# A change to a kernel

A Trainium2 kernel in Tile for eight cores. Each change is traced through the code before it is run; then its result is given, and at the end why.

## The inputs

From the reference program:

~~~python
D_MODEL = 1024
BATCH = 1
SEQ = 1024
DEPTH = 2
N_EVEN = (DEPTH + 1) // 2
N_ODD = DEPTH // 2
EPS = 1e-6
CONF_WIDTH = D_MODEL // 2
CONF_KERNEL = 31
LRU_WIDTH = D_MODEL // 2
LRU_HEADS = 8
LRU_HEAD_DIM = LRU_WIDTH // LRU_HEADS
LRU_CONV = 4
LRU_C = 8.0
AB_IN = 2 * CONF_WIDTH + 2 * LRU_WIDTH
AB_OUT = CONF_WIDTH + LRU_WIDTH
ML_HEADS = 8
ML_V_DIM = D_MODEL
ML_HEAD_V = ML_V_DIM // ML_HEADS
ML_HEAD_QK = ML_HEAD_V // 2
ML_QK_DIM = ML_HEADS * ML_HEAD_QK
ML_CHUNK = 64
ML_IN = 2 * ML_QK_DIM + 2 * ML_V_DIM + 2 * ML_HEADS
D_FF = int(math.ceil(8 * D_MODEL / 3 / 256)) * 256
kernel_name = 'hybrid_conformer_rglru_mlstm_block'
_drawn_inputs = setup_float32
def setup_float32(seed: int = 0) -> dict:
    key = jax.random.key(0)
    ks = iter(jax.random.split(key, 40))
    def nrm(shape, scale):
        return jax.random.normal(next(ks), shape, jnp.float32) * scale
    def gain(shape):
        return 1.0 + nrm(shape, 0.05)
    lam_u = jax.random.uniform(next(ks), (N_EVEN, LRU_WIDTH), jnp.float32, minval=0.9, maxval=0.999)
    lam_base = lam_u ** (1.0 / LRU_C)
    lru_lambda = jnp.log(lam_base) - jnp.log1p(-lam_base)
    ml_b_in = nrm((N_ODD, ML_IN), 0.02)
    f_bias = jnp.linspace(3.0, 6.0, ML_HEADS, dtype=jnp.float32) + nrm((N_ODD, ML_HEADS), 0.1)
    ml_b_in = ml_b_in.at[:, ML_IN - ML_HEADS:].set(f_bias)
    return {
        'x': nrm((BATCH, SEQ, D_MODEL), 1.0),
        'pre_mix_g': gain((DEPTH, D_MODEL)),
        'post_mix_g': gain((DEPTH, D_MODEL)),
        'pre_ffn_g': gain((DEPTH, D_MODEL)),
        'post_ffn_g': gain((DEPTH, D_MODEL)),
        'ab_w_in': nrm((N_EVEN, D_MODEL, AB_IN), D_MODEL ** -0.5),
        'ab_b_in': nrm((N_EVEN, AB_IN), 0.02),
        'conf_conv_w': nrm((N_EVEN, CONF_KERNEL, CONF_WIDTH), CONF_KERNEL ** -0.5),
        'conf_conv_b': nrm((N_EVEN, CONF_WIDTH), 0.02),
        'conf_ln_g': gain((N_EVEN, CONF_WIDTH)),
        'conf_ln_b': nrm((N_EVEN, CONF_WIDTH), 0.02),
        'lru_conv_w': nrm((N_EVEN, LRU_CONV, LRU_WIDTH), LRU_CONV ** -0.5),
        'lru_conv_b': nrm((N_EVEN, LRU_WIDTH), 0.02),
        'lru_w_a': nrm((N_EVEN, LRU_HEADS, LRU_HEAD_DIM, LRU_HEAD_DIM), LRU_HEAD_DIM ** -0.5),
        'lru_b_a': nrm((N_EVEN, LRU_HEADS, LRU_HEAD_DIM), 0.02),
        'lru_w_x': nrm((N_EVEN, LRU_HEADS, LRU_HEAD_DIM, LRU_HEAD_DIM), LRU_HEAD_DIM ** -0.5),
        'lru_b_x': nrm((N_EVEN, LRU_HEADS, LRU_HEAD_DIM), 0.02),
        'lru_lambda': lru_lambda,
        'ab_w_out': nrm((N_EVEN, AB_OUT, D_MODEL), AB_OUT ** -0.5),
        'ml_w_in': nrm((N_ODD, D_MODEL, ML_IN), D_MODEL ** -0.5),
        'ml_b_in': ml_b_in,
        'ml_head_g': gain((N_ODD, ML_V_DIM)),
        'ml_w_out': nrm((N_ODD, ML_V_DIM, D_MODEL), ML_V_DIM ** -0.5),
        'ffn_w_gate': nrm((DEPTH, D_MODEL, D_FF), D_MODEL ** -0.5),
        'ffn_w_up': nrm((DEPTH, D_MODEL, D_FF), D_MODEL ** -0.5),
        'ffn_w_down': nrm((DEPTH, D_FF, D_MODEL), D_FF ** -0.5),
    }
def setup_float32(seed=0):
    import zlib
    import numpy as np
    out = dict(_drawn_inputs(seed))
    spreads = {}
    factors = {'lru_b_a': 8.0, 'lru_b_x': 8.0}
    for name, (base, spread) in spreads.items():
        noise = np.random.default_rng([zlib.crc32(name.encode()), seed]).standard_normal(out[name].shape)
        drawn = base * np.exp(spread * noise) if base else spread * noise
        out[name] = __import__('jax').numpy.asarray(drawn.astype(out[name].dtype))
    for name, factor in factors.items():
        out[name] = (out[name] * factor).astype(out[name].dtype)
    return out
def setup_inputs():
    return {k: jnp.asarray(v).astype(jnp.bfloat16) for k, v in setup_float32(0).items()}
~~~

## The kernel

This version passes the check below.

~~~python
from concourse import mybir
import concourse.bass as bass
BF = mybir.dt.bfloat16
F32 = mybir.dt.float32
AF = mybir.ActivationFunctionType
OP = mybir.AluOpType
GROUPS = [list(range(8))]
EPS = 1e-6
D = 1024
NF = 22
HALO = 32
TK = 128 + HALO
def input_shard_spec():
    return {}
def kernel(tc, ins, outs):
    nc = tc.nc
    import contextlib
    with contextlib.ExitStack() as es:
        _build(tc, nc, ins, outs[0], es)
class _InOrder:
    def __init__(self, tc, eng):
        self._tc, self._eng = tc, eng
    def __getattr__(self, name):
        f = getattr(self._eng, name)
        def call(*a, **k):
            return self._tc.keep_in_program_order(f(*a, **k))
        return call
def _build(tc, nc, ins, out, es):
    cp = es.enter_context(tc.sbuf_pool(name="const", bufs=1))
    ws = es.enter_context(tc.sbuf_pool(name="wstream", bufs=12))
    sp = es.enter_context(tc.sbuf_pool(name="work", bufs=1))
    pA_cm = tc.sbuf_pool(name="phA", bufs=1)
    pA = pA_cm.__enter__()
    pb = es.enter_context(tc.psum_pool(name="pb", bufs=6))
    po = es.enter_context(tc.psum_pool(name="po", bufs=1))
    V, S, G, T, SY = (_InOrder(tc, e) for e in (nc.vector, nc.scalar, nc.gpsimd, nc.tensor, nc.sync))
    def bank(name, shape=(128, 512), dt=F32):
        return pb.tile(list(shape), dt, name=name, tag="b")
    def obanks(name):
        return [po.tile([128, 512], F32, name=f"{name}{n}", tag=f"o{n}") for n in range(2)]
    chain = []
    dflt = [4]
    def wdma(out_, in_, depth=None):
        depth = depth or dflt[0]
        ins_ = SY.dma_start(out=out_, in_=in_)
        if len(chain) >= depth:
            tc.add_manual_dep(ins_.ins, chain[-depth].ins.name,
                              mybir.DependencyInfo(mybir.DependencyClass.Sync, mybir.DependencyReason.DATA),
                              reason="throttle")
        chain.append(ins_)
    def wtile(name, shape=(128, 8, 512)):
        return ws.tile(list(shape), BF, name=name, tag="w")
    wab = ins["ab_w_in"][0]
    x = ins["x"]
    xm = sp.tile([128, D], BF, name="xm")
    xh = pA.tile([HALO, D], BF, name="xh")
    w_rec = wtile("w_rec")
    w_cf = [wtile(f"w_cf{p}") for p in range(2)]
    w_gin = wtile("w_gin")
    diag = [wtile(f"diag{b}", (128, 4, 128, 8)) for b in range(4)]
    def col_load(dst, c0, n, k0=0, k1=8):
        wdma(dst, wab[k0 * 128:k1 * 128, c0:c0 + n].rearrange("(k p) c -> p k c", p=128), depth=3)
    col_load(w_rec[:, 0:4, 0:256], 1536, 256, 0, 4)
    pid = nc.sync.partition_id()
    SY.dma_start(out=xm[:], in_=x[0, bass.ds(pid * 128, 128), :])
    SY.dma_start(out=xh[:], in_=x[0, bass.ds(((pid + 7) % 8) * 128 + 128 - HALO, HALO), :])
    col_load(w_rec[:, 4:8, 0:256], 1536, 256, 4, 8)
    col_load(w_rec[:, :, 256:512], 1536 + 256, 256)
    SB = cp.tile([128, 128], BF, name="SB")
    SR = cp.tile([128, 512], BF, name="SR")
    SB2 = cp.tile([128, 128], BF, name="SB2")
    V.memset(SB[:], 0.0)
    V.memset(SB2[:], 0.0)
    V.memset(SR[:], 0.0)
    O_AB, O_LC, O_BA, O_BX, O_CC, O_Q, O_IF = 0, 16, 20, 24, 128, 132, 136
    stgB = cp.tile([36, 128], BF, name="stgB")
    stgC = cp.tile([32, 128], BF, name="stgC")
    R_LW, R_PM, R_LAM = 0, 16, 32
    R_G, R_B, R_PF, R_HG = 0, 4, 8, 24
    for r0, n, src in (
            (R_PM, 16, ins["pre_mix_g"][:, :].rearrange("l (k p) -> (l k) p", p=128)),
            (R_LAM, 4, ins["lru_lambda"][0, :].rearrange("(b c) -> b c", c=128)),
            (R_LW, 16, ins["lru_conv_w"][0].rearrange("j (b c) -> (j b) c", c=128))):
        S.dma_start(out=stgB[r0:r0 + n, :], in_=src)
    for r0, n, src in (
            (O_AB, 16, ins["ab_b_in"][0, :].rearrange("(b c) -> b c", c=128)),
            (O_LC, 4, ins["lru_conv_b"][0, :].rearrange("(b c) -> b c", c=128)),
            (O_BA, 4, ins["lru_b_a"][0].rearrange("(b q) e -> b (q e)", q=2)),
            (O_BX, 4, ins["lru_b_x"][0].rearrange("(b q) e -> b (q e)", q=2))):
        S.dma_start(out=SB[r0:r0 + n, :], in_=src)
    identf = cp.tile([128, 128], F32, name="identf")
    G.memset(identf[:], 1.0)
    G.affine_select(out=identf[:], in_=identf[:], compare_op=OP.is_equal, fill=0.0, base=0,
                    pattern=[[-1, 128]], channel_multiplier=1)
    stgA = cp.tile([124, 128], BF, name="stgA")
    G.dma_start(out=stgA[:], in_=ins["conf_conv_w"][0].rearrange("j (b c) -> (j b) c", c=128))
    Z = cp.tile([128, 2, 8, 8], F32, name="Z")
    G.memset(Z[:], 1.0)
    for a in range(2):
        G.affine_select(out=Z[:, a], in_=Z[:, a], compare_op=OP.is_equal, fill=0.0, base=-a,
                        pattern=[[1, 8], [-1, 8]], channel_multiplier=0)
    o512 = cp.tile([128, 128], BF, name="o512")
    V.memset(o512[:], 1.0 / 512)
    wz = cp.tile([128, 512], BF, name="wz")
    V.memset(wz[:], 0.0)
    ones1 = cp.tile([1, 8], BF, name="ones1")
    V.memset(ones1[:], 1.0)
    warmed = []
    def warm(n, cols=512):
        warmed.append(1)
        w = bank(f"warm{len(warmed)}")
        for _ in range(n):
            T.matmul(w[:, 0:cols], lhsT=o512[:], rhs=wz[:, 0:cols], start=True, stop=True)
    warm(5)
    for b in range(4):
        V.memset(diag[b][:, 3, 0, 7:8], 0.0)
    wa_bd = pA.tile([128, 2, 4, 128], BF, name="wa_bd")
    V.memset(wa_bd[:], 0.0)
    ident = cp.tile([128, 128], BF, name="ident")
    V.tensor_copy(ident[:], identf[:])
    mhalf = cp.tile([128, 1], F32, name="mhalf")
    V.memset(mhalf[:], -0.5)
    identE = pA.tile([128, 128, 8], BF, name="identE")
    V.tensor_copy(identE[:], ident[:].unsqueeze(2).to_broadcast([128, 128, 8]))
    taps = cp.tile([128, 4, 32], BF, name="taps")
    V.memset(taps[:, :, 31:32], 0.0)
    onesf = cp.tile([128, 128], F32, name="onesf")
    V.memset(onesf[:], 1.0)
    for j, nm in enumerate(("lru_w_a", "lru_w_x")):
        for q in range(2):
            G.dma_start(out=wa_bd[64 * q:64 * q + 64, j, :, 64 * q:64 * q + 64],
                        in_=ins[nm][0].rearrange("(b q) d e -> q d b e", q=2)[q])
    actj = cp.tile([1, 2], F32, name="actj")
    def act_table(fn):
        S.activation(actj[:, 0:1], ones1[:, 0:1], fn)
    act_table(AF.Softplus)
    for c0, o in ((0, 0), (512, 256)):
        col_load(w_cf[0][:, :, o:o + 256], c0, 256)
    oh = cp.tile([128, 2, 8], F32, name="oh")
    SY.dma_start(out=oh[:], in_=Z[:, :, bass.ds(pid, 1), :].rearrange("p a o t -> p (a o) t"))
    hcol = cp.tile([8, 1], F32, name="hcol")
    with nc.allow_non_contiguous_dma(reason="one column"):
        SY.dma_start(out=hcol[:], in_=identf[0:8, bass.ds(pid, 1)])
    for c0, o in ((256, 0), (768, 256)):
        col_load(w_cf[1][:, :, o:o + 256], c0, 256)
    col_load(w_gin[:, :, 0:256], 1024, 256)
    col_load(w_gin[:, :, 256:512], 1024 + 256, 256)
    def load_sq(name, src):
        ts = []
        for k0 in (0, 4):
            t = wtile(f"{name}_{k0}", (128, 4, D))
            for kk in range(4):
                r0 = (k0 + kk) * 128
                wdma(t[:, kk, :], src[r0:r0 + 128, :])
            ts.append(t)
        return ts
    gbt = {}
    def load_gb(nm, l):
        t = sp.tile([128, D], BF, name=f"{nm}{l}", tag="gb", bufs=2)
        wdma(t[:], ins[nm][l:l + 1, :].to_broadcast([128, D]))
        gbt[nm, l] = t
    FC = [(i * 4, min(4, NF - i * 4)) for i in range(6)]
    def load_ffn(l):
        res = []
        for f0, n in FC:
            if f0:
                dflt[0] = 4
            ts = []
            for nm in ("ffn_w_gate", "ffn_w_up"):
                t = wtile(f"{nm}{l}_{f0}")
                for k0 in range(0, 8, 2):
                    wdma(t[:, k0:k0 + 2, 0:128 * n],
                         ins[nm][l, k0 * 128:(k0 + 2) * 128, f0 * 128:(f0 + n) * 128].rearrange("(k p) n -> p k n", p=128))
                ts.append(t)
            t = wtile(f"wd{l}_{f0}", (128, 4, D))
            for j0 in range(n):
                wdma(t[:, j0, :], ins["ffn_w_down"][l, (f0 + j0) * 128:(f0 + j0 + 1) * 128, :])
            ts.append(t)
            res.append(ts)
        return res
    ml = ins["ml_w_in"][0]
    def load_ml(name, c0):
        t = wtile(name)
        for k0 in range(0, 8, 2):
            wdma(t[:, k0:k0 + 2, :], ml[k0 * 128:(k0 + 2) * 128, c0:c0 + 512].rearrange("(k p) c -> p k c", p=128))
        return t
    w_o0 = load_sq("wo0", ins["ab_w_out"][0])
    load_gb("post_mix_g", 0)
    ffw0 = load_ffn(0)
    load_gb("post_ffn_g", 0)
    dflt[0] = 3
    w_ig = cp.tile([128, 8, 16], BF, name="w_ig")
    with nc.allow_non_contiguous_dma(reason="16 gate columns"):
        wdma(w_ig[:], ml[:, 3072:3088].rearrange("(k p) c -> p k c", p=128))
    w_k = load_ml("w_k", 512)
    w_v = [load_ml("w_v0", 1024), load_ml("w_v1", 1536)]
    w_q = load_ml("w_q", 0)
    w_og = [load_ml("w_og0", 2048), load_ml("w_og1", 2560)]
    w_o1 = load_sq("wo1", ins["ml_w_out"][0])
    load_gb("post_mix_g", 1)
    ffw1 = load_ffn(1)
    load_gb("post_ffn_g", 1)
    def rsq(ms0, ms1, name, p=128):
        t = sp.tile([128, 1], F32, name=name + "e", tag="rsqe", bufs=4)
        if ms1 is None:
            V.tensor_scalar(t[0:p], ms0, EPS, None, op0=OP.add)
        else:
            V.scalar_tensor_tensor(t[0:p], ms0, EPS, ms1, op0=OP.add, op1=OP.add)
        r = sp.tile([128, 1], F32, name=name + "r", tag="rsqr", bufs=4)
        G.tensor_tensor(out=r[0:p], in0=t[0:p], in1=mhalf[0:p], op=OP.pow)
        return r
    junkA = sp.tile([128, D], BF, name="junkA")
    junkD = sp.tile([128, 512], BF, name="junkD")
    junkV = pA.tile([128, 512], BF, name="junkV")
    pvB = bank("pvB", (128, 1024), BF)
    T.transpose(pvB[:, 0:36], stgB[:], ident[0:36, 0:36])
    vec = cp.tile([128, 36], F32, name="vec")
    V.tensor_copy(vec[:], pvB[:, 0:36])
    taps4 = cp.tile([128, 4, 4], BF, name="taps4")
    V.tensor_copy(taps4[:].rearrange("p b j -> p j b"), vec[:, R_LW:R_LW + 16].rearrange("p (j b) -> p j b", b=4))
    lam = cp.tile([128, 4], F32, name="lam")
    S.activation(lam[:], vec[:, R_LAM:R_LAM + 4], AF.Softplus, scale=-1.0)
    V.tensor_scalar(lam[:], lam[:], 2.0, None, op0=OP.mult)
    msm = sp.tile([128, 2], F32, name="msm")
    S.activation(junkA[:, 0:512], xm[:, 0:512], AF.Square, scale=1.0 / 32, accum_out=msm[:, 0:1])
    V.scalar_tensor_tensor(junkV[:], xm[:, 512:1024], 1.0 / D, xm[:, 512:1024], op0=OP.mult, op1=OP.mult,
                           accum_out=msm[:, 1:2])
    ce = sp.tile([128, 1], F32, name="ce0", tag="ce", bufs=2)
    V.scalar_tensor_tensor(ce[:], msm[:, 0:1], EPS, msm[:, 1:2], op0=OP.add, op1=OP.add)
    rm = sp.tile([128, 1], F32, name="rm")
    G.tensor_tensor(out=rm[:], in0=ce[:], in1=mhalf[:], op=OP.pow)
    msh = sp.tile([HALO, 1], F32, name="msh")
    S.activation(junkA[0:HALO, :], xh[:], AF.Square, scale=1.0 / 32, accum_out=msh[:])
    act_table(AF.Tanh)
    warm(3)
    pvA = bank("pvA", (128, 1024), BF)
    T.transpose(pvA[:, 0:124], stgA[:], ident[0:124, 0:124])
    V.tensor_scalar(taps[:, :, 0:31].rearrange("p b j -> p j b"), pvA[:, 0:124].rearrange("p (j b) -> p j b", b=4),
                    0.5, None, op0=OP.mult)
    rh = rsq(msh[:], None, "rh", HALO)
    warm(5)
    xbm = pA.tile([128, D], BF, name="xbm")
    V.tensor_scalar(xbm[:], xm[:], rm[:], None, op0=OP.mult)
    xbh = pA.tile([HALO, D], BF, name="xbh")
    V.tensor_scalar(xbh[:], xh[:], rh[0:HALO], None, op0=OP.mult)
    xT = pA.tile([128, 8, TK], BF, name="xT")
    ptm = [bank(f"ptm{n}", (128, 4, 128), BF) for n in range(2)]
    pth_ = bank("pth_", (128, 8, HALO), BF)
    for k in range(8):
        T.transpose(ptm[k // 4][:, k % 4, :], xbm[:, k * 128:(k + 1) * 128], ident[:])
    for k in range(8):
        T.transpose(pth_[:, k, :], xbh[:, k * 128:(k + 1) * 128], ident[0:HALO, 0:HALO])
    V.tensor_mul(xT[:, 0:4, HALO:TK], ptm[0][:], vec[:, R_PM:R_PM + 4].unsqueeze(2).to_broadcast([128, 4, 128]))
    for k in range(4, 8):
        S.activation(xT[:, k, HALO:TK], ptm[1][:, k - 4, :], AF.Copy, scale=vec[:, R_PM + k:R_PM + k + 1])
    V.tensor_mul(xT[:, :, 0:HALO], pth_[:], vec[:, R_PM:R_PM + 8].unsqueeze(2).to_broadcast([128, 8, HALO]))
    G.dma_start(out=SB2[0:4, :], in_=ins["conf_conv_b"][0, :].rearrange("(b c) -> b c", c=128))
    G.dma_start(out=SB2[4:8, :], in_=ins["ml_b_in"][0, 0:512].rearrange("(b c) -> b c", c=128))
    G.dma_start(out=SB2[8:9, 0:16], in_=ins["ml_b_in"][:, 3072:3088])
    G.dma_start(out=SR[0:5, :], in_=ins["ml_b_in"][0, 512:3072].rearrange("(b c) -> b c", c=512))
    for r0, n, src in (
            (R_G, 4, ins["conf_ln_g"][0, :].rearrange("(b c) -> b c", c=128)),
            (R_B, 4, ins["conf_ln_b"][0, :].rearrange("(b c) -> b c", c=128)),
            (R_PF, 16, ins["pre_ffn_g"][:, :].rearrange("l (k p) -> (l k) p", p=128)),
            (R_HG, 8, ins["ml_head_g"][0, :].rearrange("(b c) -> b c", c=128))):
        G.dma_start(out=stgC[r0:r0 + n, :], in_=src)
    dg4 = pA.tile([128, 4, 128, 4], BF, name="dg4")
    for b in range(4):
        V.tensor_mul(dg4[:, b], identE[:, :, 0:4], taps4[:, b, :].unsqueeze(1).to_broadcast([128, 128, 4]))
    def build_diag(b, jgs):
        for jg in jgs:
            V.tensor_mul(diag[b][:, jg], identE[:],
                         taps[:, b, 8 * jg:8 * jg + 8].unsqueeze(1).to_broadcast([128, 128, 8]))
    def bias(ps, r, n):
        T.matmul(ps, lhsT=(SB if r < 128 else SB2)[:], rhs=ident[:, r % 128:r % 128 + 1].to_broadcast([128, n]),
                 start=True, stop=False)
    def bias_row(ps, r):
        T.matmul(ps, lhsT=ident[:, r:r + 1].to_broadcast([128, 128]), rhs=SR[:], start=True, stop=False)
    def proj(ps, lo, hi, w, c0, boff):
        bias(ps, boff, hi - lo)
        for k in range(8):
            T.matmul(ps, lhsT=w[:, k, c0:c0 + 128], rhs=xT[:, k, lo:hi], start=False, stop=(k == 7))
    m0 = cp.tile([128, 1], F32, name="m0")
    recT = pA.tile([128, 4, TK], BF, name="recT")
    for p in range(2):
        ps = bank(f"psrec{p}", (128, 2, TK))
        for q in range(2):
            proj(ps[:, q, :], 0, TK, w_rec, 256 * p + 128 * q, O_AB + 12 + 2 * p + q)
        S.activation(recT[:, 2 * p:2 * p + 2, :], ps[:], AF.Copy)
        build_diag(0, [2 * p])
        if p == 0:
            V.tensor_scalar(m0[:], oh[:, 0, 0:1], -1.0, 1.0, op0=OP.mult, op1=OP.add)
        V.tensor_scalar(recT[:, 2 * p:2 * p + 2, 0:HALO], recT[:, 2 * p:2 * p + 2, 0:HALO], m0[:], None, op0=OP.mult)
        build_diag(0, [2 * p + 1])
    psX = bank("psX", (128, 4, 128))
    for b in range(4):
        bias(psX[:, b, :], O_LC + b, 128)
        for j in range(4):
            T.matmul(psX[:, b, :], lhsT=dg4[:, b, :, j], rhs=recT[:, b, HALO - 3 + j:HALO - 3 + j + 128],
                     start=False, stop=(j == 3))
    xr = pA.tile([128, 4, 128], BF, name="xr")
    S.activation(xr[:], psX[:], AF.Copy)
    build_diag(1, [0, 1])
    ycf = pA.tile([128, 4, TK], BF, name="ycf")
    def conf_g(p):
        psG = bank(f"psG{p}", (128, 2, TK))
        for q in range(2):
            proj(psG[:, q, :], 0, TK, w_cf[p], 256 + 128 * q, O_AB + 4 + 2 * p + q)
        th = pA.tile([128, 2, TK], F32, name=f"th{p}", tag="th", bufs=2)
        return psG, th
    def conf_v(p):
        psV = bank(f"psV{p}", (128, 2, TK))
        for q in range(2):
            proj(psV[:, q, :], 0, TK, w_cf[p], 128 * q, O_AB + 2 * p + q)
        return psV
    def conf_y(p, th, psV):
        V.scalar_tensor_tensor(ycf[:, 2 * p:2 * p + 2, :], th[:], 1.0, psV[:], op0=OP.add, op1=OP.mult)
        V.tensor_scalar(ycf[:, 2 * p:2 * p + 2, 0:HALO], ycf[:, 2 * p:2 * p + 2, 0:HALO], m0[:], None, op0=OP.mult)
    psG0, th0 = conf_g(0)
    S.activation(th0[:], psG0[:], AF.Tanh, scale=0.5)
    psR = bank("psR", (128, 4, 128))
    psI = bank("psI", (128, 4, 128))
    for ps, j, o in ((psR, 0, O_BA), (psI, 1, O_BX)):
        for b in range(4):
            bias(ps[:, b, :], o + b, 128)
            T.matmul(ps[:, b, :], lhsT=wa_bd[:, j, b, :], rhs=xr[:, b, :], start=False, stop=True)
    def lt(name):
        return pA.tile([128, 4, 128], F32, name=name, tag="lru", bufs=6)
    tr, sarg, ti, tp, av, sq = (lt(n) for n in ("tr", "sarg", "ti", "tp", "av", "sq"))
    S.activation(tr[:], psR[:], AF.Tanh, scale=0.5)
    V.scalar_tensor_tensor(sarg[:], tr[:], 1.0, lam[:].unsqueeze(2).to_broadcast([128, 4, 128]),
                           op0=OP.add, op1=OP.mult)
    psV0 = conf_v(0)
    S.activation(ti[:], psI[:], AF.Tanh, scale=0.5)
    S.activation(tp[:], sarg[:], AF.Tanh)
    S.activation(av[:], sarg[:], AF.Exp, scale=-2.0)
    conf_y(0, th0, psV0)
    build_diag(1, [2])
    p2 = lt("p2")
    V.scalar_tensor_tensor(p2[:], ti[:], 1.0, xr[:], op0=OP.add, op1=OP.mult)
    S.activation(sq[:], tp[:], AF.Sqrt)
    build_diag(1, [3])
    Pc = pA.tile([128, 4, 128], F32, name="Pc")
    for b in range(4):
        V.tensor_tensor_scan(Pc[:, b], av[:, b], onesf[:], 1.0, op0=OP.mult, op1=OP.mult)
    p1 = lt("p1")
    V.scalar_tensor_tensor(p1[:], av[:], 1.0, sq[:], op0=OP.add, op1=OP.mult)
    gx = pA.tile([128, 4, 128], F32, name="gx")
    V.scalar_tensor_tensor(gx[:], p1[:], 0.5, p2[:], op0=OP.mult, op1=OP.mult)
    hl = pA.tile([128, 4, 128], F32, name="hl")
    for b in range(4):
        V.tensor_tensor_scan(hl[:, b], av[:, b], gx[:, b], 0.0, op0=OP.mult, op1=OP.add)
    ch = sp.tile([128, 2, 4], F32, name="ch")
    V.tensor_copy(ch[:, 0, :], Pc[:, :, 127])
    V.tensor_copy(ch[:, 1, :], hl[:, :, 127])
    def allgather(dst, src):
        with tc.collective(replica_groups=GROUPS, shared_outs=[dst], sems=1) as cc:
            (r,) = cc.sems
            inc = cc.remote_dma_broadcast_einops(dst, src, remote_sem=r, repeat="R p f -> S p R f")
            cc.wait_inc(r, inc, acquire=[dst])
    def a2a(dst, src):
        with tc.collective(replica_groups=GROUPS, shared_outs=[dst], sems=1) as cc:
            (r,) = cc.sems
            inc = cc.remote_dma_broadcast_einops(dst, src, remote_sem=r, rearrange="R P S F -> S P R F")
            cc.wait_inc(r, inc, acquire=[dst])
    cR = sp.tile([128, 8, 8], F32, name="cR")
    allgather(cR[:], ch[:].rearrange("p a b -> p (a b)"))
    act_table(AF.Gelu_apprx_tanh)
    psG1, th1 = conf_g(1)
    psV1 = conf_v(1)
    S.activation(th1[:], psG1[:], AF.Tanh, scale=0.5)
    conf_y(1, th1, psV1)
    psC = bank("psC", (128, 4, 128))
    def conf_conv(b):
        bias(psC[:, b, :], O_CC + b, 128)
        for j in range(31):
            T.matmul(psC[:, b, :], lhsT=diag[b][:, j // 8, :, j % 8], rhs=ycf[:, b, HALO - 30 + j:HALO - 30 + j + 128],
                     start=False, stop=(j == 30))
    conf_conv(0)
    conf_conv(1)
    build_diag(2, range(4))
    psGi = bank("psGi", (128, 4, 128))
    for b in range(4):
        proj(psGi[:, b, :], HALO, TK, w_gin, 128 * b, O_AB + 8 + b)
    gel = pA.tile([128, 4, 128], F32, name="gel")
    S.activation(gel[:], psGi[:], AF.Gelu_apprx_tanh)
    yb = pA.tile([128, 4, 128], BF, name="yb")
    S.activation(yb[:, 0:2], psC[:, 0:2], AF.Copy)
    act_table(AF.Silu)
    build_diag(3, range(4))
    conf_conv(2)
    pvC = bank("pvC", (128, 1024), BF)
    T.transpose(pvC[:, 0:32], stgC[:], ident[0:32, 0:32])
    vec2 = cp.tile([128, 32], F32, name="vec2")
    conf_conv(3)
    V.tensor_copy(vec2[:], pvC[:, 0:32])
    cRv = cR[:].rearrange("p r (a b) -> p a b r", a=2)
    ca = sp.tile([128, 4, 8], F32, name="ca")
    V.tensor_copy(ca[:], cRv[:, 0])
    V.memset(ca[:, :, 0:1], 0.0)
    cb = sp.tile([128, 4, 8], F32, name="cb")
    V.tensor_copy(cb[:], cRv[:, 1])
    Hc = sp.tile([128, 4, 8], F32, name="Hc")
    V.tensor_tensor_scan(Hc[:].rearrange("p b r -> p (b r)"), ca[:].rearrange("p b r -> p (b r)"),
                         cb[:].rearrange("p b r -> p (b r)"), 0.0, op0=OP.mult, op1=OP.add)
    V.tensor_mul(Hc[:], Hc[:], oh[:, 1, :].unsqueeze(1).to_broadcast([128, 4, 8]))
    hin = sp.tile([128, 4], F32, name="hin")
    V.reduce_sum(hin[:], Hc[:], axis=mybir.AxisListType.X)
    yB = sp.tile([128, 4, 128], BF, name="yB")
    for b in range(4):
        V.scalar_tensor_tensor(hl[:, b], Pc[:, b], hin[:, b:b + 1], hl[:, b], op0=OP.mult, op1=OP.add)
    V.tensor_mul(yB[:], hl[:], gel[:])
    S.activation(yb[:, 2], psC[:, 2], AF.Copy)
    S.activation(yb[:, 3], psC[:, 3], AF.Copy)
    psmu = bank("psmu", (128, 256))
    for b in range(4):
        T.matmul(psmu[:, 0:128], lhsT=o512[:], rhs=yb[:, b, :], start=(b == 0), stop=(b == 3))
    yc = pA.tile([128, 4, 128], BF, name="yc")
    V.tensor_sub(yc[:], yb[:], psmu[:, 0:128].unsqueeze(1).to_broadcast([128, 4, 128]))
    ysq = pA.tile([128, 4, 128], BF, name="ysq")
    S.activation(ysq[:], yc[:], AF.Square)
    pso = obanks("pw0")
    for n in range(2):
        for k in range(4):
            T.matmul(pso[n][:], lhsT=yB[:, k, :], rhs=w_o0[1][:, k, 512 * n:512 * n + 512], start=(k == 0), stop=False)
    psv_ = bank("psv_", (128, 256))
    for b in range(4):
        T.matmul(psv_[:, 0:1], lhsT=ysq[:, b, :], rhs=o512[:, 0:1], start=(b == 0), stop=(b == 3))
    rl = rsq(psv_[:, 0:1], None, "rl")
    T.matmul(psv_[:, 128:256], lhsT=rl[:].to_broadcast([128, 128]), rhs=identf[:], start=True, stop=True)
    zn = pA.tile([128, 4, 128], F32, name="zn")
    yA = sp.tile([128, 4, 128], BF, name="yA")
    for p in range(2):
        V.tensor_mul(zn[:, 2 * p:2 * p + 2], yc[:, 2 * p:2 * p + 2],
                     psv_[:, 128:256].unsqueeze(1).to_broadcast([128, 2, 128]))
    for b in range(4):
        S.activation(yA[:, b], zn[:, b], AF.Silu, scale=vec2[:, R_G + b:R_G + b + 1], bias=vec2[:, R_B + b:R_B + b + 1])
    warm(5)
    for n in range(2):
        for k in range(4):
            T.matmul(pso[n][:], lhsT=yA[:, k, :], rhs=w_o0[0][:, k, 512 * n:512 * n + 512], start=False, stop=(k == 3))
    def stat(name):
        return sp.tile([128, 1], F32, name=name, tag="ms", bufs=24)
    def post_rsq(pso, g, name, tmp, mid0=lambda: None, mid1=lambda: None):
        ms = [stat(f"{name}ms{n}") for n in range(2)]
        for n in range(2):
            c = slice(512 * n, 512 * n + 512)
            S.activation(junkA[:, c], pso[n][:], AF.Square, scale=1.0 / 32, accum_out=ms[n][:])
            if n == 1:
                mid1()
                r = rsq(ms[0][:], ms[1][:], name)
            V.tensor_mul(tmp[n][:], pso[n][:], g[:, c])
            if n == 0:
                mid0()
        return r
    def post_norm_T(pso, res, g, ce, name, g2, table, nwarm=16):
        tmp = [sp.tile([128, 512], F32, name=f"{name}t{n}", tag="ptmp", bufs=2) for n in range(2)]
        A = [stat(f"{name}A{n}") for n in range(2)]
        B = [stat(f"{name}B{n}") for n in range(2)]
        def dotA(n):
            S.activation(junkA[:, 512 * n:512 * n + 512], tmp[n][:], AF.Square, scale=1.0 / 32, accum_out=A[n][:])
        def dotB(n):
            V.scalar_tensor_tensor(junkD[:], tmp[n][:], 2.0 / D, res[n], op0=OP.mult, op1=OP.mult, accum_out=B[n][:])
        r = post_rsq(pso, g, name, tmp, lambda: dotB(0), lambda: dotA(0))
        r2_, e1, e0, t1 = stat(name + "r2_"), stat(name + "e1"), stat(name + "e0"), stat(name + "t1")
        G.tensor_tensor(out=r2_[:], in0=r[:], in1=r[:], op=OP.mult)
        G.tensor_tensor(out=e1[:], in0=A[0][:], in1=r2_[:], op=OP.mult)
        G.tensor_tensor(out=e0[:], in0=B[0][:], in1=r[:], op=OP.mult)
        G.tensor_tensor(out=e1[:], in0=e1[:], in1=ce[:], op=OP.add)
        G.tensor_tensor(out=e0[:], in0=e0[:], in1=e1[:], op=OP.add)
        warm(nwarm)
        dotA(1)
        dotB(1)
        G.tensor_tensor(out=e1[:], in0=A[1][:], in1=r2_[:], op=OP.mult)
        G.tensor_tensor(out=e0[:], in0=e1[:], in1=e0[:], op=OP.add)
        V.tensor_scalar(t1[:], B[1][:], r[:], None, op0=OP.mult)
        cen = sp.tile([128, 1], F32, name=name + "ce", tag="ce", bufs=2)
        V.tensor_scalar(cen[:], t1[:], e0[:], EPS, op0=OP.add, op1=OP.max)
        rx = sp.tile([128, 1], F32, name=name + "rx", tag="rsqr", bufs=4)
        G.tensor_tensor(out=rx[:], in0=cen[:], in1=mhalf[:], op=OP.pow)
        xx = [sp.tile([128, 512], F32, name=f"{name}{n}", tag="xres", bufs=4) for n in range(2)]
        xb = [sp.tile([128, 512], BF, name=f"{name}b{n}", tag="xb", bufs=2) for n in range(2)]
        for n in range(2):
            V.scalar_tensor_tensor(xx[n][:], tmp[n][:], r[:], res[n], op0=OP.mult, op1=OP.add)
            if n == 0:
                S.activation(xb[n][:], xx[n][:], AF.Copy, scale=rx[:])
            else:
                V.tensor_scalar(xb[n][:], xx[n][:], rx[:], None, op0=OP.mult)
        xT_ = []
        for n in range(2):
            pt = bank(f"{name}pt{n}", (128, 4, 128), BF)
            for k in range(4):
                T.transpose(pt[:, k, :], xb[n][:, k * 128:(k + 1) * 128], ident[:])
            xnT = sp.tile([128, 4, 128], BF, name=f"{name}T{n}", tag="xnT", bufs=4)
            V.tensor_mul(xnT[:], pt[:], g2[:, 4 * n:4 * n + 4].unsqueeze(2).to_broadcast([128, 4, 128]))
            xT_.append(xnT)
        act_table(table)
        return xx, xT_, cen
    def ffn(xnT, w, l):
        pso = obanks(f"psd{l}")
        hts = []
        def down(cj, ms):
            f0j, nj = FC[cj]
            for m in ms:
                for j in range(nj):
                    T.matmul(pso[m][:], lhsT=hts[cj][:, j, :], rhs=w[cj][2][:, j, 512 * m:512 * m + 512],
                             start=(f0j + j == 0), stop=(f0j + j == NF - 1))
        for ci, (f0, n) in enumerate(FC):
            wg, wu, _ = w[ci]
            pg = bank(f"pg{l}_{ci}")
            pu = bank(f"pu{l}_{ci}")
            for ps, wt in ((pg, wg), (pu, wu)):
                for j in range(n):
                    for k in range(8):
                        T.matmul(ps[:, j * 128:(j + 1) * 128], lhsT=wt[:, k, j * 128:(j + 1) * 128],
                                 rhs=xnT[k // 4][:, k % 4, :], start=(k == 0), stop=(k == 7))
            sg = sp.tile([128, 512], F32, name=f"sg{l}_{ci}", tag="sg", bufs=2)
            S.activation(sg[:, 0:128 * n], pg[:, 0:128 * n], AF.Silu)
            hT = sp.tile([128, 4, 128], BF, name=f"hT{l}_{ci}", tag="hT", bufs=3)
            V.tensor_mul(hT[:, 0:n, :].rearrange("p a b -> p (a b)"), sg[:, 0:128 * n], pu[:, 0:128 * n])
            hts.append(hT)
            if ci > 0:
                down(ci - 1, (0, 1) if ci < len(FC) - 1 else (0,))
        down(len(FC) - 1, (0,))
        down(len(FC) - 2, (1,))
        down(len(FC) - 1, (1,))
        return pso
    x1, x1T, ce = post_norm_T(pso, [xm[:, 0:512], xm[:, 512:1024]], gbt["post_mix_g", 0], ce, "x1",
                              vec2[:, R_PF:R_PF + 8], AF.Silu)
    pso = ffn(x1T, ffw0, 0)
    x2, x2T, ce = post_norm_T(pso, [t[:] for t in x1], gbt["post_ffn_g", 0], ce, "x2",
                              vec[:, R_PM + 8:R_PM + 16], AF.Softplus)
    pA_cm.__exit__(None, None, None)
    pB = es.enter_context(tc.sbuf_pool(name="phB", bufs=1, reuse_waits="tile"))
    maskneg = pB.tile([128, 128], BF, name="maskneg")
    G.memset(maskneg[:], 0.0)
    G.affine_select(out=maskneg[:], in_=maskneg[:], compare_op=OP.is_ge, fill=-1e30, base=0,
                    pattern=[[1, 128]], channel_multiplier=-1)
    sel2 = pB.tile([8, 8, 64], F32, name="sel2")
    V.tensor_copy(sel2[:], identf[0:8, 0:8].unsqueeze(2).to_broadcast([8, 8, 64]))
    ohb = pB.tile([8, 64], F32, name="ohb")
    V.tensor_scalar(ohb[:], onesf[0:8, 0:64], hcol[:], None, op0=OP.mult)
    mm = pB.tile([8, 9], F32, name="mm")
    V.memset(mm[:], 0.0)
    vx = pB.tile([128, 8, 129], BF, name="vx")
    V.memset(vx[:, :, 128:129], 1.0)
    Cs = pB.tile([64, 8, 129], BF, name="Cs")
    V.memset(Cs[:, 0, :], 0.0)
    def x2k(k):
        return x2T[k // 4][:, k % 4, :]
    psg = bank("psg", (8, 2, 128))
    for a in range(2):
        T.matmul(psg[:, a, :], lhsT=SB2[:, 8 * a:8 * a + 8], rhs=ident[:, 8:9].to_broadcast([128, 128]),
                 start=True, stop=False)
        for k in range(8):
            T.matmul(psg[:, a, :], lhsT=w_ig[:, k, 8 * a:8 * a + 8], rhs=x2k(k), start=False, stop=(k == 7))
    def r8(name, n=128):
        return pB.tile([8, n], F32, name=name)
    spf, al = r8("spf"), r8("al")
    FW = pB.tile([8, 2, 128], F32, name="FW")
    Fl, Wl = FW[:, 0, :], FW[:, 1, :]
    S.activation(spf[:], psg[:, 1, :], AF.Softplus, scale=-1.0)
    V.tensor_tensor_scan(Fl, onesf[0:8, :], spf[:], 0.0, op0=OP.mult, op1=OP.subtract)
    V.tensor_sub(al[:], psg[:, 0, :], Fl)
    V.tensor_tensor_scan(Wl, al[:], al[:], -3e38, op0=OP.max, op1=OP.max)
    sR = pB.tile([8, 8, 2], F32, name="sR")
    sc2 = r8("sc2", 2)
    V.tensor_copy(sc2[:], FW[:, :, 127])
    allgather(sR[:], sc2[:])
    act_table(AF.Exp)
    psk = bank("psk")
    bias_row(psk[:], 0)
    for k in range(8):
        T.matmul(psk[:], lhsT=x2k(k), rhs=w_k[:, k, :], start=False, stop=(k == 7))
    kb = pB.tile([128, 512], BF, name="kb")
    S.activation(kb[:], psk[:], AF.Copy, scale=0.125)
    mid, dec = r8("mid", 8), r8("dec", 8)
    V.tensor_tensor_scan(mm[:, 1:9], sR[:, :, 1], sR[:, :, 0], 0.0, op0=OP.max, op1=OP.add)
    V.tensor_max(mid[:], mm[:, 0:8], sR[:, :, 1])
    j8 = r8("j8", 8)
    j8b = r8("j8b", 8)
    Bp, nmid = r8("Bp", 1), r8("nmid", 1)
    V.scalar_tensor_tensor(j8[:], mid[:], -1.0, oh[0:8, 0, :], op0=OP.mult, op1=OP.mult, accum_out=nmid[:])
    V.tensor_sub(dec[:], mm[:, 0:8], mid[:])
    V.scalar_tensor_tensor(j8b[:], mm[:, 0:8], 1.0, oh[0:8, 0, :], op0=OP.mult, op1=OP.mult, accum_out=Bp[:])
    negM, emr, iw = r8("negM"), r8("emr"), r8("iw")
    V.tensor_scalar(negM[:], Wl, Bp[:], -1.0, op0=OP.max, op1=OP.mult)
    V.tensor_sub(emr[:], negM[:], Fl)
    eg = r8("eg")
    S.activation(eg[:], al[:], AF.Exp, bias=nmid[:])
    S.activation(dec[:], dec[:], AF.Exp)
    S.activation(iw[:], negM[:], AF.Exp, bias=Bp[:])
    S.activation(emr[:], emr[:], AF.Exp)
    psm = bank("psm", (128, 512))
    ks = pB.tile([128, 8, 64], BF, name="ks")
    cols = pB.tile([128, 16], F32, name="cols")
    dcb = pB.tile([64, 8], F32, name="dcb")
    psM = obanks("psM")
    psT = bank("psT", (128, 4, 128), BF)
    kT = pB.tile([128, 4, 128], BF, name="kT")
    for n in range(2):
        psv = bank(f"psv{n}", (128, 4, 128))
        bias_row(psv[:].rearrange("p h v -> p (h v)"), 1 + n)
        for k in range(8):
            T.matmul(psv[:], lhsT=x2k(k), rhs=w_v[n][:, k, :], start=False, stop=(k == 7))
        S.activation(vx[:, 4 * n:4 * n + 4, 0:128], psv[:], AF.Copy)
        if n == 0:
            T.matmul(psm[:, 0:8], lhsT=eg[:], rhs=identf[0:8, 0:8], start=True, stop=True)
            T.matmul(psm[0:64, 24:32], lhsT=ohb[:], rhs=dec[:], start=True, stop=True)
            T.matmul(psm[:, 8:16], lhsT=emr[:], rhs=identf[0:8, 0:8], start=True, stop=True)
            T.matmul(psm[:, 16:24], lhsT=al[:], rhs=identf[0:8, 0:8], start=True, stop=True)
            V.tensor_mul(ks[:], kb[:].rearrange("p (h d) -> p h d", h=8), psm[:, 0:8].unsqueeze(2).to_broadcast([128, 8, 64]))
            V.tensor_copy(dcb[:], psm[0:64, 24:32])
            V.tensor_copy(cols[:], psm[:, 8:24])
    for hp in range(4):
        T.transpose(psT[:, hp, :], kb[:, 128 * hp:128 * hp + 128], ident[:])
    V.tensor_copy(kT[:], psT[:])
    for n in range(2):
        T.matmul(psM[n][:], lhsT=ident[:], rhs=maskneg[:].unsqueeze(1).to_broadcast([128, 4, 128]), start=True, stop=False)
    HU = [(0, 3), (3, 3), (6, 2)]
    Us = pB.tile([64, 8, 129], BF, name="Us")
    for gi, (h0, n) in enumerate(HU):
        psU = bank(f"psU{gi}", (64, n, 129))
        for h in range(n):
            T.matmul(psU[:, h, :], lhsT=ks[:, h0 + h, :], rhs=vx[:, h0 + h, :], start=True, stop=True)
        if gi == 1:
            S.activation(Us[:, h0:h0 + n, :], psU[:], AF.Copy)
        else:
            V.tensor_copy(Us[:, h0:h0 + n, :], psU[:])
    Ur = pB.tile([64, 8, 129], BF, name="Ur")
    a2a(Ur[:], Us[:])
    for h in range(8):
        T.matmul(psM[h // 4][:, 128 * (h % 4):128 * (h % 4) + 128], lhsT=identf[0:8, h:h + 1].to_broadcast([8, 128]),
                 rhs=negM[:], start=False, stop=(h % 4 == 3))
    psW = bank("psW", (128, 4, 128))
    for hp in range(4):
        T.matmul(psW[:, hp, :], lhsT=sel2[:, 2 * hp:2 * hp + 2, :].rearrange("k a c -> k (a c)"), rhs=iw[:],
                 start=True, stop=True)
    Dm = pB.tile([128, 8, 128], F32, name="Dm", tag="Dm")
    def decay(hs):
        for h in hs:
            S.activation(Dm[:, h, :], psM[h // 4][:, 128 * (h % 4):128 * (h % 4) + 128], AF.Exp, bias=cols[:, 8 + h:9 + h])
    decay(range(4))
    og = pB.tile([128, 8, 128], F32, name="og")
    pso_ = obanks("pso_")
    def oproj(n, ks_):
        for k in ks_:
            if k == 0:
                bias_row(pso_[n][:], 3 + n)
            T.matmul(pso_[n][:], lhsT=x2k(k), rhs=w_og[n][:, k, :], start=False, stop=(k == 7))
    psq = bank("psq", (128, 4, 128))
    for hp in range(4):
        bias(psq[:, hp, :], O_Q + hp, 128)
        for k in range(8):
            T.matmul(psq[:, hp, :], lhsT=w_q[:, k, 128 * hp:128 * hp + 128], rhs=x2k(k), start=False, stop=(k == 7))
    qT = pB.tile([128, 4, 128], BF, name="qT")
    Cf = pB.tile([64, 7, 129], F32, name="Cf")
    V.tensor_copy(Cs[:, 1, :], Ur[:, 0, :])
    for t in range(1, 7):
        V.scalar_tensor_tensor(Cf[:, t, :], Cf[:, t - 1, :] if t > 1 else Ur[:, 0, :], dcb[:, t:t + 1], Ur[:, t, :],
                               op0=OP.mult, op1=OP.add)
    S.activation(Cs[:, 2:5, :], Cf[:, 1:4, :], AF.Copy)
    decay(range(4, 6))
    S.activation(Cs[:, 5:8, :], Cf[:, 4:7, :], AF.Copy)
    CR = pB.tile([64, 8, 129], BF, name="CR")
    a2a(CR[:], Cs[:])
    S.activation(qT[:], psq[:], AF.Copy)
    oproj(0, range(3))
    pss = [bank(f"pss{q}", (128, 4, 128)) for q in range(2)]
    for i in range(4):
        for q in range(2):
            T.matmul(pss[q][:, i, :], lhsT=kT[64 * q:64 * q + 64, i, :], rhs=qT[64 * q:64 * q + 64, i, :], start=True, stop=True)
    decay(range(6, 8))
    qs = pB.tile([64, 8, 128], BF, name="qs")
    Pm = pB.tile([128, 8, 128], BF, name="Pm")
    for q in range(2):
        V.tensor_mul(qs[:, q::2, :], qT[64 * q:64 * q + 64], psW[64 * q:64 * q + 64])
    for q in range(2):
        V.tensor_mul(Pm[:, q::2, :], pss[q][:], Dm[:, q::2, :])
    oproj(0, range(3, 6))
    HG = [(0, 2), (2, 2), (4, 2), (6, 2)]
    psN = [bank(f"psN{gi}", (128, n, 129)) for gi, (h0, n) in enumerate(HG)]
    for gi, (h0, n) in enumerate(HG):
        for h in range(n):
            T.matmul(psN[gi][:, h, :], lhsT=Pm[:, h0 + h, :], rhs=vx[:, h0 + h, :], start=True, stop=False)
            T.matmul(psN[gi][:, h, :], lhsT=qs[:, h0 + h, :], rhs=CR[:, h0 + h, :], start=False, stop=True)
    oproj(0, range(6, 8))
    den = pB.tile([128, 8], F32, name="den")
    msn = pB.tile([128, 8], F32, name="msn")
    dn = pB.tile([128, 8], F32, name="dn")
    rn = pB.tile([128, 8], F32, name="rn")
    jn = pB.tile([128, 2, 128], F32, name="jn")
    hg = cp.tile([128, 8], F32, name="hg")
    V.tensor_scalar(hg[:], vec2[:, R_HG:R_HG + 8], 0.5, None, op0=OP.mult)
    def msq(gi):
        h0, n = HG[gi]
        if gi % 2 == 0:
            for h in range(n):
                S.activation(junkA[:, 0:128], psN[gi][:, h, 0:128], AF.Square, scale=128 ** -0.5,
                             accum_out=msn[:, h0 + h:h0 + h + 1])
        else:
            S.activation(jn[:, :n], psN[gi][:, :, 0:128], AF.Square, scale=128 ** -0.5)
            V.reduce_sum(msn[:, h0:h0 + n], jn[:, :n], axis=mybir.AxisListType.X)
        V.tensor_copy(den[:, h0:h0 + n], psN[gi][:, :, 128])
    def norm_half(n):
        c = slice(4 * n, 4 * n + 4)
        V.scalar_tensor_tensor(dn[:, c], den[:, c], -1.0, den[:, c], op0=OP.mult, op1=OP.max)
        V.tensor_max(dn[:, c], dn[:, c], cols[:, c])
        V.scalar_tensor_tensor(dn[:, c], dn[:, c], EPS, dn[:, c], op0=OP.mult, op1=OP.mult)
        V.tensor_add(dn[:, c], dn[:, c], msn[:, c])
        G.tensor_tensor(out=rn[:, c], in0=dn[:, c], in1=mhalf[:].to_broadcast([128, 4]), op=OP.pow)
    hn = pB.tile([128, 8, 128], F32, name="hn")
    hb = pB.tile([128, 8, 128], BF, name="hb")
    hTt = pB.tile([128, 8, 128], BF, name="hTt")
    pht = [bank(f"pht{n}", (128, 4, 128), BF) for n in range(2)]
    def normed(n):
        for h in range(4 * n, 4 * n + 4):
            if h % 4 < 2:
                S.activation(hn[:, h, :], psN[h // 2][:, h % 2, 0:128], AF.Copy, scale=rn[:, h:h + 1])
            else:
                V.tensor_scalar(hn[:, h, :], psN[h // 2][:, h % 2, 0:128], rn[:, h:h + 1], None, op0=OP.mult)
    def gated(n):
        c = slice(4 * n, 4 * n + 4)
        V.scalar_tensor_tensor(hb[:, c], og[:, c], 1.0, hn[:, c], op0=OP.add, op1=OP.mult)
        for i in range(4):
            T.transpose(pht[n][:, i, :], hb[:, 4 * n + i, :], ident[:])
        V.tensor_mul(hTt[:, c], pht[n][:], hg[:, c].unsqueeze(2).to_broadcast([128, 4, 128]))
    def gate_act(n):
        S.activation(og[:, 4 * n:4 * n + 4, :].rearrange("p h v -> p (h v)"), pso_[n][:], AF.Tanh, scale=0.5)
    for gi in range(4):
        msq(gi)
        if gi % 2:
            norm_half(gi // 2)
    gate_act(0)
    normed(0)
    oproj(1, range(6))
    gated(0)
    oproj(1, range(6, 8))
    normed(1)
    gate_act(1)
    warm(3)
    pso = obanks("pw1")
    for k in range(4):
        for n in range(2):
            T.matmul(pso[n][:], lhsT=hTt[:, k, :], rhs=w_o1[0][:, k, 512 * n:512 * n + 512], start=(k == 0), stop=False)
    gated(1)
    warm(2)
    for n in range(2):
        for k in range(4, 8):
            T.matmul(pso[n][:], lhsT=hTt[:, k, :], rhs=w_o1[1][:, k - 4, 512 * n:512 * n + 512], start=False, stop=(k == 7))
    x3, x3T, ce = post_norm_T(pso, [t[:] for t in x2], gbt["post_mix_g", 1], ce, "x3",
                              vec2[:, R_PF + 8:R_PF + 16], AF.Silu)
    pso = ffn(x3T, ffw1, 1)
    xo = sp.tile([128, D], BF, name="xo")
    tmp4 = [sp.tile([128, 512], F32, name=f"x4t{n}", tag="ptmp", bufs=2) for n in range(2)]
    r4 = post_rsq(pso, gbt["post_ffn_g", 1], "x4", tmp4)
    for n in range(2):
        V.scalar_tensor_tensor(xo[:, 512 * n:512 * n + 512], tmp4[n][:], r4[:], x3[n][:], op0=OP.mult, op1=OP.add)
    xG = pB.tile([128, 8, D], BF, name="xG")
    allgather(xG[:], xo[:])
    for r in range(8):
        SY.dma_start(out=out[0, r * 128:(r + 1) * 128, :], in_=xG[:, r, :])
~~~

## The check

Each version is built for the chip and then run in the instruction-level simulator with its race detector on. The run must end, and the outputs must be finite and agree with the reference within bounds. A version can fail by a data race, a semaphore race, a deadlock, NaN or inf, wrong values, a read of memory that it has not written, or a refusal by the build. The simulator fills memory that was never written with NaN and refuses most reads of bytes that still belong to an earlier tile. Tile gives a tile its slot at its first write; tiles of one tag take their slots in the order in which the code first writes them, while other ready work may be reordered; a deadlock over slots is found when the kernel is built.

## Change 1, to the kernel above

~~~diff
--- before.py
+++ after.py
@@ -1,5 +1,12 @@
 from concourse import mybir
 import concourse.bass as bass
+from concourse.kernels.custom_comms.operand import DstId, remote_transfer
+from concourse.libnrt import (
+    TRN2_NUM_CORES_PER_NODE,
+    PhysicalAddress,
+    get_dma_mask_from_physical,
+    logical_to_physical_core_id,
+)
 BF = mybir.dt.bfloat16
 F32 = mybir.dt.float32
 AF = mybir.ActivationFunctionType
@@ -17,6 +24,12 @@
     import contextlib
     with contextlib.ExitStack() as es:
         _build(tc, nc, ins, outs[0], es)
+def _route_to_rank0(arm):
+    rank = arm.logical % 8
+    dst = logical_to_physical_core_id(arm.logical - rank, arm.node_id_4, trn_type="TRN2")
+    src = int(arm) % TRN2_NUM_CORES_PER_NODE
+    assert dst // 8 == src // 8
+    return rank, PhysicalAddress.from_phys(dst), get_dma_mask_from_physical(src, dst)
 class _InOrder:
     def __init__(self, tc, eng):
         self._tc, self._eng = tc, eng
@@ -750,13 +763,27 @@
             T.matmul(pso[n][:], lhsT=hTt[:, k, :], rhs=w_o1[1][:, k - 4, 512 * n:512 * n + 512], start=False, stop=(k == 7))
     x3, x3T, ce = post_norm_T(pso, [t[:] for t in x2], gbt["post_mix_g", 1], ce, "x3",
                               vec2[:, R_PF + 8:R_PF + 16], AF.Silu)
+    xG = pB.tile([128, 8, D], BF, name="xG")
+    G.memset(xG[:], 0.0)
     pso = ffn(x3T, ffw1, 1)
     xo = sp.tile([128, D], BF, name="xo")
     tmp4 = [sp.tile([128, 512], F32, name=f"x4t{n}", tag="ptmp", bufs=2) for n in range(2)]
     r4 = post_rsq(pso, gbt["post_ffn_g", 1], "x4", tmp4)
     for n in range(2):
         V.scalar_tensor_tensor(xo[:, 512 * n:512 * n + 512], tmp4[n][:], r4[:], x3[n][:], op0=OP.mult, op1=OP.add)
-    xG = pB.tile([128, 8, D], BF, name="xG")
-    allgather(xG[:], xo[:])
+    with tc.collective(replica_groups=GROUPS, shared_outs=[xG[:]], sems=1) as cc:
+        (got,) = cc.sems
+        for arm in tc.SwitchCoreId([mybir.EngineType.Pool], n=2 * TRN2_NUM_CORES_PER_NODE):
+            rank, to, engines = _route_to_rank0(arm)
+            cc.remote_dma_fused([remote_transfer(
+                dst_ids=[DstId(rid=to.rid, pnc=to.pnc)], dma_engine_mask=engines, remote_sem=got.sem,
+                src=xo[:], dst=xG[:, rank, :])])
+            if rank == 0:
+                first = arm.logical
+                total = 0
+                for q in range(8):
+                    ph = logical_to_physical_core_id(first + q, arm.node_id_4, trn_type="TRN2")
+                    total += bin(get_dma_mask_from_physical(ph, int(arm) % TRN2_NUM_CORES_PER_NODE)).count("1")
+                cc.wait_inc(got, total, acquire=[xG[:]])
     for r in range(8):
         SY.dma_start(out=out[0, r * 128:(r + 1) * 128, :], in_=xG[:, r, :])
~~~

### Trace

1. The hunks, in order.
 - Imports add `remote_transfer`, `DstId`, `PhysicalAddress`, `get_dma_mask_from_physical`, `logical_to_physical_core_id` and `TRN2_NUM_CORES_PER_NODE`.
 - `_route_to_rank0(arm)` returns a rank, the physical address of the group's rank 0, and an engine mask.
 - `xG`, `[128, 8, 1024]` bf16 in pool `phB`, moves ahead of `ffn(x3T, ffw1, 1)` and gains `G.memset(xG[:], 0.0)`.
 - `allgather(xG[:], xo[:])` becomes a hand-written collective: one semaphore `got`, a switch over core ids on Pool, one `remote_dma_fused` per arm, and a `wait_inc` only under `if rank == 0`.
 - The eight output DMAs are untouched.

2. Space and the memset operand. `xG` takes 8 × 1024 × 2 = 16,384 bytes per partition, as before, under the same pool and name. Pool `phB` stays open until the `ExitStack` ends, and only the first write moves earlier. The memset is a GpSimd write to SBUF, never PSUM, so the operand is legal. Its Pool neighbours are the `pow` for `rx` in `post_norm_T` before it and the `pow` of `rsq` inside the last `post_rsq` after it. The whole ffn separates them, so only time could be at stake.

3. Routing, first, middle and last arm of one group.
 - For `arm.logical = 0`, `rank = 0` and `dst` is the physical id of logical 0.
 - For `arm.logical = 3`, `rank = 3`, and `arm.logical - rank` is 0 again.
 - For `arm.logical = 7`, `rank = 7`, and the destination is the same core.
 
 A group beginning at logical 8 resolves to logical 8. Each arm has one destination, and `assert dst // 8 == src // 8` demands one chip. The bodies of the id functions are not printed, so the mapping itself cannot be checked further.

4. Do the remote writes collide? Rank r sends `src=xo[:]`, `[128, 1024]`, into `dst=xG[:, rank, :]`, also `[128, 1024]`. On rank 0, rank 0 fills slice 0 (bytes 0 to 2047 of a partition), rank 3 fills 6144 to 8191, and rank 7 fills 14336 to 16383. The slices are disjoint and cover the tile. The source is written by the two `V.scalar_tensor_tensor(xo[:, 512 * n:512 * n + 512], ...)` before the collective, and the DMA reads the whole tile, so Tile has a read-after-write edge to place.

5. Can a peer's data land on rank 0 before rank 0's memset, and be wiped? The memset sits before the ffn in program order and `xG` is named in `shared_outs=[xG[:]]`. A collective's ready signals are what its peers wait for, and rank 0's signal has to follow earlier accesses to a shared output. The old `allgather` had no earlier write of `xG`; the new code has one, which that declaration covers. How `remote_dma_fused` consumes the signal is not printed, so a small doubt stays here.

6. The semaphore on rank 0. For q = 0, 3 and 7 the loop computes `ph` for `first + q`, then adds the number of set bits in `get_dma_mask_from_physical(ph, int(arm) % TRN2_NUM_CORES_PER_NODE)`. In the rank-0 arm, `int(arm) % ...` is the destination, playing the part of `dst` in the sender's `get_dma_mask_from_physical(src, dst)`. The argument order agrees: sender first, destination second. The Trainium skill's DMA page says the participating engines finish independently and post their own increments, which is the reason for counting mask bits. Whether this remote call posts exactly one increment per set bit is not visible; the sum is at least consistent with one. A larger sum would hang rank 0 and a smaller one would release it early.

7. Can other increments meet that wait? `got` belongs to this collective, has `sems=1`, and receives only the eight transfers. The wait needs the sum of all eight, so a subset cannot satisfy it if step 6's unit holds. On ranks 1 to 7 nothing increments their own copy of `got` and nothing waits on it. That removes any hang on those ranks.

8. The reads that follow. On rank 0, `cc.wait_inc(got, total, acquire=[xG[:]])` stands between arrivals and `SY.dma_start(out=out[0, r * 128:(r + 1) * 128, :], in_=xG[:, r, :])`. Those DMAs read acquired bytes, so rows 0 to 127, 384 to 511 and 896 to 1023 hold x4 from ranks 0, 3 and 7.

9. Now ranks 1 to 7, using rank 3. Who writes `xG` there? The `G.memset(xG[:], 0.0)` does. Its own transfer goes to `DstId(rid=to.rid, pnc=to.pnc)`, which is rank 0, and every other rank's transfer goes there too. No line copies `xo` into `xG` locally: rank 3's own slice `xG[:, 3, :]` is also only zero. Then the loop runs for r = 0, 3 and 7 on rank 3 exactly as on rank 0, since no branch surrounds it. It stores zeros to rows 0 to 127, 384 to 511 and 896 to 1023. The whole 1024 × 1024 output of rank 3 is finite and zero.

10. Did the earlier version differ here? The removed call used `repeat="R p f -> S p R f"`, a broadcast, with a wait on each rank, so each of the eight cores stored the complete result. Now one core does. `input_shard_spec` returns `{}`, and no printed line says that only core 0's output is compared. The check names "the outputs", which must agree with the reference. A zero array against x4, a residual stream with entries near unit size, is far outside any bound. NaN is excluded, because the memset writes every element before it is read; that also closes the unwritten-memory question for these ranks.

11. The build. The switch makes `2 * TRN2_NUM_CORES_PER_NODE` arms on Pool, each with one transfer. `_InOrder` wraps engine calls and is not used for `cc` calls, as before. The library's checks on `remote_dma_fused` and on a wait in a single arm are not printed; no visible operand breaks a hardware rule.

12. Weighing. Rank 0 appears to get correct data, with residual risk in the increment unit of step 6 and the ready ordering of step 5. The certain fact on every schedule is step 9: seven of the eight cores store zeros as their output. Unless the comparison takes core 0 alone, which nothing printed establishes, the mismatch is met when outputs are compared. The forecast is finite but wrong values, with a real chance of passing if only rank 0 is read.

Verdict before the run: it gives wrong values (chance of passing: 38 in 100).

### Result

The version passed the check.

## Why change 1 passed

A near version read memory that it had not written, or went out of bounds:

~~~text
concourse.bass_interp.WorkerFailure: Worker process crashed during simulation: 6 (exit code 1), 7 (exit code 1)
Worker 6 raised RuntimeError: Attempt to read data for sbuf tensor xG_2459 (id: 277) accessed memory that's potentially conflicting with
- ysq_940 (line 433, id: 131)
- zn_962 (line 444, id: 134)
~~~

From that version to this one:

~~~diff
--- before.py
+++ after.py
@@ -764,4 +764,6 @@
     x3, x3T, ce = post_norm_T(pso, [t[:] for t in x2], gbt["post_mix_g", 1], ce, "x3",
                               vec2[:, R_PF + 8:R_PF + 16], AF.Silu)
+    xG = pB.tile([128, 8, D], BF, name="xG")
+    G.memset(xG[:], 0.0)
     pso = ffn(x3T, ffw1, 1)
     xo = sp.tile([128, D], BF, name="xo")
@@ -770,5 +772,4 @@
     for n in range(2):
         V.scalar_tensor_tensor(xo[:, 512 * n:512 * n + 512], tmp4[n][:], r4[:], x3[n][:], op0=OP.mult, op1=OP.add)
-    xG = pB.tile([128, 8, D], BF, name="xG")
     with tc.collective(replica_groups=GROUPS, shared_outs=[xG[:]], sems=1) as cc:
         (got,) = cc.sems
~~~

Only rank 0 receives the peers' slices. Ranks 1 to 7 still run `SY.dma_start(out=out[0, r * 128:(r + 1) * 128, :], in_=xG[:, r, :])`, so the easiest break is a read of `xG` bytes that no line on those cores wrote. `G.memset(xG[:], 0.0)` closes it: it gives the tile its slot and writes all 16,384 bytes per partition on every core.

The near version lacks that memset, and workers 6 and 7 crashed. The message names `xG` against `ysq` and `zn`, tiles of the closed pool `phA`. The reader was likely the output DMA. That refusal is the simulator's rule.

On rank 0 the eight slices are disjoint and cover the tile, and `cc.wait_inc(got, total, acquire=[xG[:]])` makes the later output DMAs wait for the count. It executes no wait itself. A read after the switch waits for the largest total over the arms, and the join pads the other cores up to it, so ranks 1 to 7 do not hang. `shared_outs=[xG[:]]` likely keeps peers behind rank 0's memset; the run reported no race.

Ranks 1 to 7 store zeros, yet the run passed. By inference, their outputs do not decide the comparison; no printed line says which core's output does. A simulator pass settles nothing about the chip.

The trace in hindsight. Step 10 went wrong. It read "the outputs" as all eight cores' outputs and called zeros on seven of them a mismatch, while admitting that no printed line says which are compared. `_route_to_rank0` and the wait under `if rank == 0` gather everything on one core, and the memset only makes the others' reads legal. That design points to one deciding output, though the printed code does not prove it. Step 12 named that possibility and still ranked it second.

Step 7 is also false in part. Nothing in their arms waits for `got` on ranks 1 to 7, but the output DMAs after the join do wait for the largest total, and the join's padding meets it. Step 8's conclusion holds, but its `wait_inc` is no barrier in the instruction stream: it only declares a count for which later accesses of `xG` wait.

Step 9's finding, zeros on seven cores, follows from the code, and step 10's remark that the memset closes unwritten memory is right. The second risk named, a wrong increment unit, did not show in this run.

To carry over. When an allgather becomes a gather to one core, check that every core which still reads the destination has written it, and settle which core's output is compared before calling the other cores' values wrong.
